# A change to a kernel

A Trainium2 kernel in Tile for eight cores. Each change is traced through the code before it is run; then its result is given, and at the end why.

## The inputs

From the reference program:

~~~python
D_MODEL = 1024
BATCH = 1
SEQ = 2048
DEPTH = 2
GRID_W = 64
CTX_LEN = 256
EPS = 1e-6
POOL_GROUPS = 4
POOL_WINDOWS = (2, 4, 8, 16)
POOL_WIDTH = D_MODEL // 4
POOL_GROUP_DIM = POOL_WIDTH // POOL_GROUPS
HEAD_DIM = 128
N_Q_HEADS = (D_MODEL - POOL_WIDTH) // HEAD_DIM
N_KV_HEADS = 2
ATT_WIDTH = N_Q_HEADS * HEAD_DIM
KV_WIDTH = N_KV_HEADS * HEAD_DIM
Q_BLOCK = 128
ROPE_THETA = 10000.0
ROPE_FREQS = HEAD_DIM // 4
EVEN_SPLITS = (POOL_WIDTH, 2 * POOL_WIDTH, 2 * POOL_WIDTH + ATT_WIDTH,
               2 * POOL_WIDTH + ATT_WIDTH + KV_WIDTH, 2 * POOL_WIDTH + ATT_WIDTH + 2 * KV_WIDTH)
EVEN_IN = 2 * POOL_WIDTH + 2 * ATT_WIDTH + 2 * KV_WIDTH
EVEN_MIX = POOL_WIDTH + ATT_WIDTH
HY_ORDER = 2
HY_WIDTH = 3 * D_MODEL // 4
HY_EMB = 33
HY_BANDS = (HY_EMB - 1) // 2
HY_HIDDEN = 64
HY_DECAY_TARGET = 1e-2
HY_FAST_DECAY = 0.3
HY_SLOW_DECAY = 1.5
FN_WIDTH = D_MODEL - HY_WIDTH
ODD_IN = (HY_ORDER + 2) * HY_WIDTH + 2 * FN_WIDTH
ODD_MIX = HY_WIDTH + FN_WIDTH
~~~

The reference program's inputs, by name, type and shape, before any split over the cores:

~~~text
x: bfloat16 [1, 2048, 1024]
c: bfloat16 [1, 1024]
ctx: bfloat16 [1, 256, 1024]
c_ctx: bfloat16 [1024]
w_mod: bfloat16 [2, 1024, 3072]
b_mod: bfloat16 [2, 3072]
norm_g: bfloat16 [2, 1024]
ev_w_in: bfloat16 [1, 1024, 2560]
ev_w_out: bfloat16 [1, 1024, 1024]
pool_w: bfloat16 [1, 4, 64, 64]
pool_scale: bfloat16 [1, 256]
q_norm_g: bfloat16 [1, 128]
k_norm_g: bfloat16 [1, 128]
od_w_in: bfloat16 [1, 1024, 3584]
od_w_out: bfloat16 [1, 1024, 1024]
hy_conv_w: bfloat16 [1, 3, 2304]
hy_conv_b: bfloat16 [1, 2304]
hy_w1: bfloat16 [1, 33, 64]
hy_b1: bfloat16 [1, 64]
hy_w2: bfloat16 [1, 64, 64]
hy_b2: bfloat16 [1, 64]
hy_w3: bfloat16 [1, 64, 3072]
hy_freq: bfloat16 [1, 64]
hy_skip: bfloat16 [1, 2, 768]
fn_w: bfloat16 [1, 256, 256]
final_g: bfloat16 [1024]
~~~

## The kernel

This version passes the check below. Parts that the changes do not touch are left out, as marked.

~~~python
import math
import numpy as np
import ml_dtypes
import concourse.bass as bass
import concourse.tile as tile
from concourse import mybir
from concourse.libnrt import PhysicalAddress
from concourse.replica_groups import get_dma_mask_from_physical, logical_to_physical_core_id
BF = mybir.dt.bfloat16
FH = mybir.dt.float16
F32 = mybir.dt.float32
ALU = mybir.AluOpType
ACTF = mybir.ActivationFunctionType
AX = mybir.AxisListType
RG = [list(range(8))]
ALLAX = ("core_a", "core_b", "hbm")
NBF = ml_dtypes.bfloat16
DBG = None
def input_shard_spec():
    return {
        "x": (None, ALLAX, None),
        "ctx": (None, ALLAX, None),
        "w_mod": (None, None, ALLAX),
        "b_mod": (None, ALLAX),
    }
# ... lines 26 to 28 left out
    row, col = t // 64, t % 64
# ... lines 30 to 78 left out
    def stage_a(na):
        a = np.arange(na)
        w = np.zeros((na, 32))
        for r in range(32):
            f1 = r if r <= 16 else r - 16
            ph = 2 * np.pi * a * f1 / 32
            w[:, r] = np.cos(ph) if r <= 16 else -np.sin(ph)
        return w
# ... lines 87 to 128 left out
def _filter_consts():
    L = 2048
# ... lines 131 to 150 left out
def _fn_cs():
    k = np.arange(256)
    th = 2 * np.pi * (np.outer(k, k) % 256) / 256
    n = 1.0 / math.sqrt(2048.0 * 256.0)
    return np.stack([np.cos(th) * n, np.sin(th) * n], 1).reshape(256, 512)
def kernel(tc, ins, outs):
    nc = tc.nc
    dbg = DBG
    def inl(name, arr, dt=NBF):
        return nc.inline_tensor(np.ascontiguousarray(np.asarray(arr).astype(dt)), name=name)
# ... lines 161 to 181 left out
    with ExitStack() as st:
# ... lines 183 to 185 left out
        wk = st.enter_context(tc.sbuf_pool(name="work", bufs=2))
        dp = st.enter_context(tc.tile_pool(name="dram", bufs=1, space=bass.MemoryType.DRAM))
        pp = st.enter_context(tc.psum_pool(name="psum", bufs=1))
        def ps(shape, dt=F32, tag="s", name="ps"):
            bufs = {"s": 5, "t": 2, "o": 1}[tag]
            return pp.tile(shape, dt, tag=tag, name=name, bufs=bufs)
        def T(shape, dt=BF, name="t", tag=None, pool=None, **kw):
            return (pool or cp).tile(shape, dt, name=name, tag=tag or name, **kw)
        def RING(shape, name, dt=BF):
            return cp.tile(shape, dt, name=name, tag="ring", bufs=4)
        def BIG(shape, name, dt=BF):
            return cp.tile(shape, dt, name=name, tag="big6", bufs=4)
        def evac(out_ap, in_ap):
            evn[0] += 1
            if evn[0] % 2:
                nc.scalar.copy(out_ap, in_ap)
            else:
                nc.vector.tensor_copy(out_ap, in_ap)
        def dump(name, ap):
            if dbg is not None and name in dbg:
                shape = list(ap.shape)
                d = nc.dram_tensor("dbg_" + name, shape, ap.dtype)
                nc.sync.dma_start(out=d[tuple(slice(None) for _ in shape)], in_=ap)
# ... lines 209 to 218 left out
        emb = wk.tile([33, 2, 2, 256], BF, name="emb", tag="sqj")
# ... lines 220 to 225 left out
        xt = T([128, 2, 1024], name="xt", tag="xt")
# ... lines 227 to 254 left out
        def rpow(out_ap, ss_ap, inv_n, post=1.0):
            p, n = ss_ap.shape
            tmp = wk.tile([128, 16], F32, name="rpt")
            nc.vector.tensor_scalar(tmp[:p, :n], ss_ap, inv_n / (post * post), 1e-6 / (post * post), op0=ALU.mult, op1=ALU.add)
            nc.gpsimd.tensor_tensor(out_ap, tmp[:p, :n], nhalf[:p, :n], op=ALU.pow)
        cth = wk.tile([128, 2, 8], F32, name="cth")
        nc.scalar.activation(cth[:], cc_raw[:], ACTF.Tanh, scale=0.5)
        cth2 = wk.tile([128, 2, 8], F32, name="cth2")
# ... lines 263 to 268 left out
        def modulate_mm(l):
            m_loc = T([2, 384], FH, name="m_loc%d" % l)
            pm = ps([2, 384], tag="t")
            for k in range(8):
                nc.tensor.matmul(pm[:], cc[:, k, :], wm[:, l, k, :], start=(k == 0), stop=False)
            nc.tensor.matmul(pm[:], ones_b[0:1, 0:2], bm[0:1, l, :], start=False, stop=True)
            nc.vector.tensor_copy(m_loc[:], pm[:])
            return m_loc
        def modulate_x(l, m_loc):
            m_all = T([2, 8, 384], FH, name="m_all%d" % l, tag=("bigB", "hkT")[l])
            m_alls[l] = m_all
            with tc.collective(replica_groups=RG, shared_outs=[m_all[:]], sems=1) as c_:
                inc = c_.remote_dma_broadcast_einops(m_all[:], m_loc[:], remote_sem=c_.sems[0], repeat="R p f -> S p R f")
                c_.wait_inc(c_.sems[0], inc, acquire=[m_all[:]])
        def mrow(l, t):
            n0 = t * 128
            return m_alls[l][0:2, n0 // 384, n0 % 384:n0 % 384 + 128]
        def modparams(l):
            pm = ps([128, 16, 2], tag="t")
            for t in range(16):
                nc.tensor.matmul(pm[:, t, :], mrow(l, t), IDH[0:2, 0:2], start=True, stop=True)
            nc.vector.tensor_copy(modp[:, l, 0, :, :], pm[:, 0:8, :])
            sc1 = wk.tile([128, 8, 2], F32, name="sc1")
            nc.vector.tensor_scalar(sc1[:], pm[:, 8:16, :], 1.0, None, op0=ALU.add)
            nc.vector.tensor_tensor(modp[:, l, 1, :, :], sc1[:], prm[:, l * 8:(l + 1) * 8].unsqueeze(2).to_broadcast([128, 8, 2]), op=ALU.mult)
        def gates(l):
            for hh in range(2):
                pm = ps([128, 512], tag="t")
                for t in range(4):
                    nc.tensor.matmul(pm[:, t * 128:(t + 1) * 128], selg[:], mrow(l, 16 + hh * 4 + t), start=True, stop=True)
                nc.scalar.copy(gateb[:, l, hh * 512:(hh + 1) * 512], pm[:])
        m_loc0 = modulate_mm(0)
        sq_junk = wk.tile([128, 1024], BF, name="sqj", tag="sqj")
# ... lines 302 to 330 left out
        IDH = T([128, 128], FH, name="IDH")
        nc.vector.tensor_copy(IDH[:], ID)
        IDF = T([128, 128], F32, name="IDF")
# ... lines 334 to 343 left out
        def u_h2a():
            fpf_ = fpf
            nc.vector.tensor_scalar(fpf_[:, 0:1], prm[:, 92:93], 1.0 / (2 * math.pi), None, op0=ALU.mult)
            nc.vector.tensor_scalar(fpf_[:, 1:3], prm[:, 93:95], fpf_[:, 0:1], None, op0=ALU.mult)
            p1 = ps([128, 256], tag="t")
            for i in range(2):
                for hl in range(2):
                    nc.tensor.matmul(p1[64 * i:64 * (i + 1), :], w1s[:], emb[:, i, hl, :], start=(hl == 0), stop=(hl == 1))
            sin_layer(h1f[:], p1[:], 1)
            nc.vector.tensor_copy(h1h[:], h1f[:])
            nc.vector.tensor_tensor(h1l[:], h1f[:], h1h[:], op=ALU.subtract)
        def u_h2b():
            p2 = ps([128, 256], tag="t")
            for i in range(2):
                sl = slice(64 * i, 64 * (i + 1))
                nc.tensor.matmul(p2[sl, :], w2s[sl, :], h1h[sl, :], start=True, stop=False)
                nc.tensor.matmul(p2[sl, :], w2s[sl, :], h1l[sl, :], start=False, stop=True)
            sin_layer(h2l[:], p2[:], 2)
        fpf = T([128, 4], F32, name="fpf")
        MAGIC = 12582912.0
        def sin_layer(out_t, pmm, bcol):
            u = wk.tile([128, 256], F32, name="fu", tag="sth")
            nc.vector.tensor_scalar(u[:], pmm, fpf[:, 0:1], fpf[:, bcol:bcol + 1], op0=ALU.mult, op1=ALU.add)
            r = wk.tile([128, 256], F32, name="fr", tag="tg")
            nc.vector.tensor_scalar(r[:], u[:], MAGIC, None, op0=ALU.add)
            nc.vector.scalar_tensor_tensor(u[:], r[:], MAGIC, u[:], op0=ALU.subtract, op1=ALU.subtract)
            nc.scalar.activation(out_t, u[:], ACTF.Sin, scale=-6.2831850)
        h1f = wk.tile([128, 256], F32, name="h1f", tag="tg")
# ... lines 372 to 405 left out
        KV = T([128, 1092], FH, name="KV", tag="KV")
# ... lines 407 to 413 left out
        for h in range(2):
# ... lines 415 to 418 left out
            kb = wk.tile([128, 288], FH, name="qb", tag="qb")
            nc.scalar.copy(kb[:], pk[:])
            sq = wk.tile([128, 288], BF, name="qsq", tag="qsq")
            nc.scalar.activation(sq[:], pk[:], ACTF.Square)
            kbs.append(kb)
            sqs.append(sq)
        def vproj(t, c0, n, out_ap, eng):
            m = 128 if t < 2 else 32
            pv = ps([128, 256], tag="t")
            for k in range(8):
                nc.tensor.matmul(pv[0:m, :], hT[:, k, t * 128:t * 128 + m], Wkv[:, k, c0:c0 + 256], start=(k == 0), stop=(k == 7))
            nc.scalar.copy(out_ap, pv[0:m, :].rearrange("p (h c) -> p h c", h=2) if len(out_ap.shape) == 3 else pv[0:m, :])
        vproj(0, 256, 256, KVv[:, 0, :, 0:128], 0)
        for h in range(2):
# ... lines 433 to 437 left out
            t1 = wk.tile([128, 288], F32, name="qt1", tag="qt1")
            nc.vector.tensor_tensor(t1[:], pks[h][:], Ct[:, 1, :], op=ALU.mult)
            t2 = wk.tile([128, 288], F32, name="qt2", tag="qt2")
# ... lines 441 to 446 left out
        hkd = [dp.tile([96, 4096], BF, name="hkd%d" % o) for o in range(2)]
        nrm = T([96, 2, 4], F32, name="nrm")
        skt = T([96, 2], F32, name="skt")
        hks = {}
# ... lines 451 to 454 left out
        def hk_mm(o, i, ch):
            if (o, i) not in hks:
                if o:
                    both = T([96, 2, 2048], name="hk1", tag="x1")
                    hks[1, 0], hks[1, 1] = both[:, 0, :], both[:, 1, :]
                else:
                    hks[o, i] = BIG([96, 2048], "hk")
            p3 = ps([96, 512], tag="t")
            nc.tensor.matmul(p3[:], w3s[64 * i:64 * (i + 1), o, :], h2a[64 * i:64 * (i + 1), ch * 2:(ch + 1) * 2, :].rearrange("p a b -> p (a b)"), start=True, stop=True)
            dst = hks[o, i][:, ch * 512:(ch + 1) * 512]
            if o and ch % 2 and not (i and ch == 3):
                hp = wk.tile([96, 512], BF, name="hp", tag="sth")
                nc.scalar.copy(hp[:], p3[:])
                nc.gpsimd.tensor_tensor(dst, hp[:], decay[:, i, ch * 512:(ch + 1) * 512], op=ALU.mult)
            else:
                nc.vector.tensor_tensor(dst, p3[:], decay[:, i, ch * 512:(ch + 1) * 512], op=ALU.mult)
        def hk_abs(o, i, c2):
            hj = wk.tile([96, 1024], BF, name="hj", tag="sqj")
            nc.scalar.activation(hj[:], hks[o, i][:, c2 * 1024:(c2 + 1) * 1024], ACTF.Abs, accum_out=nrm[:, o, i * 2 + c2:i * 2 + c2 + 1])
        hk_absu = [(o, i, c2) for o in range(2) for i in range(2) for c2 in range(2)]
        def hk_fin(o):
            nr = wk.tile([96, 4], F32, name="nr")
            nc.vector.reduce_sum(nr[:, 0:1], nrm[:, o, :], axis=AX.X)
            nc.vector.tensor_scalar(nr[:, 1:2], nr[:, 0:1], 1e-6, None, op0=ALU.add)
            nc.vector.reciprocal(nr[:, 2:3], nr[:, 1:2])
            k0 = wk.tile([96, 1], F32, name="k0")
            nc.vector.scalar_tensor_tensor(k0[:], hks[o, 0][:, 0:1], nr[:, 2:3], skt[:, o:o + 1], op0=ALU.mult, op1=ALU.add)
            for i in range(2):
                nc.vector.tensor_scalar(hks[o, i][:], hks[o, i][:], nr[:, 2:3], None, op0=ALU.mult)
            nc.vector.tensor_copy(hks[o, 0][:, 0:1], k0[:])
            nc.vector.memset(hks[o, 1][:, 0:1], 0.0)
            for i in range(2):
                sync.dma_start(out=hkd[o][:, i * 2048:(i + 1) * 2048], in_=hks[o, i][:])
        hk_units = [(o, i, ch) for o in range(2) for i in range(2) for ch in range(4)]
        vproj(1, 256, 256, KVv[:, 1, :, 0:128], 0)
        hk_mm(*hk_units[0])
        cv = T([32, 2, 129], FH, name="cv")
        nc.vector.memset(cv[:, :, 128:129], 1.0)
        vproj(2, 256, 256, cv[:, :, 0:128], 0)
        hk_mm(*hk_units[1])
        ed_in = dp.tile([48, 258], FH, name="ed_in")
        ed_out = dp.tile([8, 48, 258], FH, name="ed_out")
# ... lines 497 to 499 left out
        vproj(0, 512, 256, av[:, 0, 0:256], 0)
        hk_mm(*hk_units[2])
        hk_abs(*hk_absu[0])
        sync.dma_start(out=ed_in[32:40, :], in_=av[0:8, 0, :])
# ... lines 504 to 509 left out
        vproj(1, 512, 256, av[:, 1, 0:256], 0)
        hk_mm(*hk_units[3])
        sync.dma_start(out=ed_in[40:48, :], in_=av[120:128, 1, :])
        dump("KV", KV[:])
        dump("av", av[:])
        KVa = T([128, 8, 1092], FH, name="KVa", tag="bigB")
        gates(0)
        edv = ed_out[:, :, :].rearrange("r a b -> (r a b)")
# ... lines 518 to 527 left out
        def q_rest(h, pk, kb, sq):
            pr = ps([128, 256])
            nc.tensor.matmul(pr[:], rotg[:, 0, :], kb[:, 0:256], start=True, stop=True)
            for t in range(2):
                nc.tensor.matmul(qss[:, h * 2 + t:h * 2 + t + 1], sq[:, t * 128:(t + 1) * 128], ones_b[:, 0:1], start=True, stop=True)
            t1 = wk.tile([128, 288], F32, name="qt1", tag="qt1")
            nc.vector.tensor_tensor(t1[:, 0:256], pk[:], Ct[:, 0, 0:256], op=ALU.mult)
            t2 = wk.tile([128, 288], F32, name="qt2", tag="qt2")
            nc.vector.tensor_tensor(t2[:, 0:256], pr[:], cs[:, 1, 0:256], op=ALU.mult)
            nc.vector.tensor_tensor(qT[:, h, :], t1[:, 0:256], t2[:, 0:256], op=ALU.add)
        for h in range(6):
# ... lines 539 to 541 left out
            kb = wk.tile([128, 288], FH, name="qb", tag="qb")
            nc.scalar.copy(kb[:, 0:256], pk[:])
            sq = wk.tile([128, 288], BF, name="qsq", tag="qsq")
# ... lines 545 to 559 left out
        CV = T([128, 2, 258], FH, name="CV")
# ... lines 561 to 573 left out
        def silu2(out_ap, in_ps, n, tag):
            th = wk.tile([128, 512], F32, name="sth", tag="sth")
            nc.scalar.activation(th[:, 0:n], in_ps, ACTF.Tanh, scale=0.5)
            nc.vector.scalar_tensor_tensor(out_ap, th[:, 0:n], 1.0, in_ps, op0=ALU.add, op1=ALU.mult)
        def kslice(h, b):
            if b < 4:
                return [(i * 256, KVa[:, 2 * b + i, h * 288:h * 288 + 256]) for i in range(2)]
            return [(0, KVa[:, :, h * 288 + 256:h * 288 + 288])]
        def vtile(h, kt):
            if kt < 16:
                c0 = 576 + (kt % 2) * 258 + h * 129
                return KVa[:, kt // 2, c0:c0 + 129]
            return CV[:, kt - 16, h * 129:(h + 1) * 129]
        bg = T([128, 2, 768], name="bg", tag="bg")
        ag = T([128, 2, 256], name="ag")
        yT = T([128, 8, 256], FH, name="yT", tag="yT")
        psc = T([128, 2], F32, name="psc")
        nc.vector.tensor_scalar(psc[:], prm[:, 88:90], 0.5, None, op0=ALU.mult)
        def silu_pair(out_ap, pv_ap, n):
            th = wk.tile([128, 512], F32, name="sth", tag="sth")
            nc.scalar.activation(th[:, 0:n], pv_ap, ACTF.Tanh, scale=0.5)
            yield
            nc.vector.scalar_tensor_tensor(out_ap, th[:, 0:n], 1.0, pv_ap, op0=ALU.add, op1=ALU.mult)
        def u_bg(t, c0, c1, tag="t"):
            pv = ps([128, 512], tag=tag)
            for k in range(8):
                nc.tensor.matmul(pv[:, 0:c1 - c0], hT[:, k, t * 128:(t + 1) * 128], Wb[:, k, c0:c1], start=(k == 0), stop=(k == 7))
            yield
            yield from silu_pair(bg[:, t, c0:c1], pv[:, 0:c1 - c0], c1 - c0)
        def u_ag(g):
            pv = ps([128, 256], tag="t")
            for k in range(8):
                nc.tensor.matmul(pv[:], wap[:, k * 256 + g * 128:k * 256 + (g + 1) * 128], hT[:, k, 0:256], start=(k == 0), stop=(k == 7))
            yield
            yield from silu_pair(ag[:, g, :], pv[:], 256)
        def u_pool(cg):
            pd = ps([128, 256], tag="t")
            for gi in range(2):
                g = cg * 2 + gi
                for t in range(3):
                    lh = av[:, t, g * 64:(g + 1) * 64] if t < 2 else halo[:, g * 64:(g + 1) * 64]
                    nc.tensor.matmul(pd[gi * 64:(gi + 1) * 64, :], lh, plb[:, g, t, :], start=(t == 0), stop=(t == 2))
            yield
            dT = wk.tile([128, 256], FH, name="dT", tag="qb")
            nc.scalar.copy(dT[:], pd[:])
            yield
            py = ps([128, 256], tag="t")
            nc.tensor.matmul(py[:], pw[:, cg, :], dT[:], start=True, stop=True)
            nc.vector.scalar_tensor_tensor(yT[:, cg, :], py[:], psc[:, cg:cg + 1], ag[:, cg, :], op0=ALU.mult, op1=ALU.mult)
        def u_gate(l, hh):
            pm = ps([128, 512], tag="t")
            for t in range(4):
                nc.tensor.matmul(pm[:, t * 128:(t + 1) * 128], selg[:], mrow(l, 16 + hh * 4 + t), start=True, stop=True)
            yield
            nc.scalar.activation(gateb[:, l, hh * 512:(hh + 1) * 512], pm[:], ACTF.Copy, scale=0.5)
        def u_modp(l):
            yield
            yield
            modparams(l)
        def drain(g):
            for _ in g:
                pass
        pre = [u_bg(t, c0, c1, "s") for t in range(2) for (c0, c1) in ((0, 512), (512, 768))]
        for n_, g in enumerate(pre):
            next(g)
            hk_mm(*hk_units[10 + n_])
            next(g)
            next(g, None)
            if n_ in (1, 3):
                hk_abs(*hk_absu[4 + n_ // 2])
            if n_ == 0:
                hk_fin(0)
        FM = T([128, 2, 512], name="FM")
        def u_fm(ko):
            pf = ps([128, 512], tag="t")
            for half in range(2):
                for k in range(2):
                    nc.tensor.matmul(pf[:, half * 256:(half + 1) * 256], fcs[:, k, half * 256 + ko * 128:half * 256 + (ko + 1) * 128], fw[:, k, :], start=(k == 0), stop=(k == 1))
            yield
            nc.scalar.copy(FM[:, ko, :], pf[:])
        w1v = ins["od_w_in"][0, :, :].rearrange("(k p) n -> p k n", p=128)
        W1 = {}
        def ldw1(nm, c0, c1):
            W1[nm] = RING([128, 8, c1 - c0], "W1" + nm)
            nc.sync.dma_start(out=W1[nm][:], in_=w1v[:, :, c0:c1])
        hkT = {}
        def ld_hkT(o):
            hkT[o] = T([128, 24, 128], name="hkT", tag="hkT")
            sync.dma_start(out=hkT[o][:], in_=hkd[o][:, :].rearrange("(q c) (a b) -> (c a) q b", c=4, b=128))
        M = ps([128, 512], tag="o")
        yball = T([128, 2, 6, 128], FH, name="yball")
        def att_mm(h, q, b):
            sb = ps([128, 512] if b < 4 else [128, 256])
            for (o, kap) in kslice(h // 3, b):
                nc.tensor.matmul(sb[:, o:o + 256], qT[:, h, q * 128:(q + 1) * 128], kap, start=True, stop=True)
            return sb
        class Step:
            pass
        def att_max(s_, b):
            n = 512 if b < 4 else 256
            nc.vector.reduce_max(s_.mx5[:, b:b + 1], s_.S[b][:, 0:n], axis=AX.X)
        def att_bias(s_):
            hq = s_.h * 2 + s_.q
            s_.mx = wk.tile([128, 8], F32, name="mx")
            nc.vector.tensor_scalar(s_.mx[:, 0:5], s_.mx5[:, 0:5], nrq[:, hq:hq + 1], 3.0e38, op0=ALU.mult, op1=ALU.min, accum_out=s_.mx[:, 5:6])
        def att_exp(s_, b):
            hq = s_.h * 2 + s_.q
            if b == 0:
                s_.P = BIG([128, 2304], "P", FH)
            n = 512 if b < 4 else 256
            nc.scalar.activation(s_.P[:, b * 512:b * 512 + n], s_.S[b][:, 0:n], ACTF.Exp, bias=s_.mx[:, 5:6], scale=rq[:, hq:hq + 1])
        def new_step(h, q):
            s_ = Step()
            s_.h, s_.q, s_.S = h, q, {}
            s_.mx5 = wk.tile([128, 8], F32, name="mx5")
            return s_
        def att_T(s_, g3):
            if g3 == 0:
                s_.PT = BIG([128, 18, 128], "PT", FH)
            pt = ps([128, 6, 128], FH, tag="t")
            for i in range(6):
                kt = g3 * 6 + i
                nc.tensor.transpose(pt[:, i, :], s_.P[:, kt * 128:(kt + 1) * 128], IDH[:])
            return pt
        def att_pv(s_, c):
            if s_ is not None:
                if c == 0:
                    s_.po = M[:, (s_.h % 2) * 256:(s_.h % 2) * 256 + 129]
                for kt in range(c * 6, c * 6 + 6):
                    nc.tensor.matmul(s_.po[:, 0:129], s_.PT[:, kt, :], vtile(s_.h // 3, kt), start=(kt == 0), stop=(kt == 17))
        def att_recip(s_):
            s_.li = wk.tile([128, 1], F32, name="li")
            nc.vector.reciprocal(s_.li[:], s_.po[:, 128:129])
        def att_norm(s_):
            nc.vector.scalar_tensor_tensor(yball[:, s_.q, s_.h, :], s_.po[:, 0:128], s_.li[:], bg[:, s_.q, s_.h * 128:(s_.h + 1) * 128], op0=ALU.mult, op1=ALU.mult)
        def att_yT(q, h0, h1):
            pt = ps([128, h1 - h0, 128], FH, tag="t")
            for h in range(h0, h1):
                nc.tensor.transpose(pt[:, h - h0, :], yball[:, q, h, :], IDH[:])
            nc.vector.tensor_scalar(yT[:, 2 + h0:2 + h1, q * 128:(q + 1) * 128], pt[:], 0.5, None, op0=ALU.mult)
        def u_yT(q, h0, h1):
            att_yT(q, h0, h1)
            yield
        def u_wo(q, hh, n2):
            c0 = hh * 512 + n2 * 256
            pw_ = ps([128, 256], tag="t")
            for k in range(8):
                nc.tensor.matmul(pw_[:], yT[:, k, q * 128:(q + 1) * 128], wo0[hh][:, k, n2 * 256:(n2 + 1) * 256], start=(k == 0), stop=(k == 7))
            nc.vector.tensor_tensor(x1[:, q, c0:c0 + 256], pw_[:], xt[:, q, c0:c0 + 256], op=ALU.add)
            yield
        steps = [(h, q) for q in range(2) for h in range(6)]
        def u_hk(*us):
            for u_ in us:
                hk_mm(*u_)
            yield
        def u_hkabs(n_):
            yield
            hk_abs(*hk_absu[n_])
            yield
        def u_hkfin():
            yield
            yield
            hk_fin(1)
        fill = {0: [u_hk(hk_units[14]), u_hkabs(6)], 1: [u_hk(hk_units[15])], 2: [u_ag(0), u_hkabs(7)], 3: [u_ag(1), u_hkfin()], 4: [u_pool(0), u_modp(1)], 5: [u_pool(1), u_fm(0)], 6: [u_gate(1, 0), u_fm(1)], 7: [u_yT(0, 0, 6), u_gate(1, 1)],
                8: [u_wo(0, 0, 0)], 9: [u_wo(0, 0, 1)], 10: [u_wo(0, 1, 0)], 11: [u_yT(1, 0, 4), u_wo(0, 1, 1)]}
        cur = new_step(*steps[0])
        for b in range(5):
            cur.S[b] = att_mm(cur.h, cur.q, b)
            att_max(cur, b)
        nc.vector.tensor_scalar(nrq[:], rq[:], -1.0, None, op0=ALU.mult)
        att_bias(cur)
        ml1 = modulate_mm(1)
        modulate_x(1, ml1)
        prev = None
        nxt = new_step(*steps[1])
        x1 = None
        wap = RING([128, 5120], "wap")
        sync.dma_start(out=wap[:, 0:2048].rearrange("p (k n) -> p k n", k=8), in_=w0v[:, :, 256:512])
        plb = wap[:, 2048:5120].rearrange("p (a b c) -> p a b c", a=4, b=3)
        sync.dma_start(out=wap[:, 2048:5120], in_=d_pool[bass.ds(pid, 1), :, :].rearrange("o p f -> (o p) f"))
        FB = T([128, 17, 3, 128], name="FB")
        sync.dma_start(out=FB[:].rearrange("p a b c -> p (a b c)"), in_=d_fb[:, :])
        wov = ins["ev_w_out"][0, :, :].rearrange("(k p) n -> p k n", p=128)
        wo0 = []
        for hh in range(2):
            w_ = RING([128, 8, 512], "wo0")
            sync.dma_start(out=w_[:], in_=wov[:, :, hh * 512:(hh + 1) * 512])
            wo0.append(w_)
        fcs = T([128, 2, 512], name="fcs", tag="cxt")
        sync.dma_start(out=fcs[:], in_=d_fcs[:, :].rearrange("(k p) n -> p k n", p=128))
        fw = T([128, 2, 256], name="fw", tag="uF")
        sync.dma_start(out=fw[:], in_=ins["fn_w"][0, :, :].rearrange("(k p) n -> p k n", p=128))
        for i_ in range(len(steps)):
            fl = fill.get(i_, [])
            if i_ == 0:
                ldw1("v", 0, 768)
            if i_ == 2:
                for hh in range(2):
                    nc.gpsimd.tensor_tensor(wo0[hh][:], wo0[hh][:], gateb[:, 0, hh * 512:(hh + 1) * 512].unsqueeze(1).to_broadcast([128, 8, 512]), op=ALU.mult)
            if i_ == 4:
                ldw1("f", 3072, 3584)
            if i_ == 7:
                x1 = T([128, 2, 1024], F32, name="x1")
            if i_ == 8:
                ld_hkT(0)
            def phase(fl):
                for f in fl:
                    next(f, None)
            if i_ == 0:
                phase(fl)
            def smm(b):
                if nxt:
                    nxt.S[b] = att_mm(nxt.h, nxt.q, b)
            def smax(b):
                if nxt:
                    att_max(nxt, b)
            att_exp(cur, 0)
            smm(0)
            smax(0)
            att_pv(prev, 2)
            phase(fl)
            att_exp(cur, 1)
            smm(1)
            smax(1)
            p0 = att_T(cur, 0)
            phase(fl)
            att_exp(cur, 2)
            smm(2)
            smax(2)
            p1 = att_T(cur, 1)
            att_exp(cur, 3)
            smm(3)
            smax(3)
            att_exp(cur, 4)
            smm(4)
            smax(4)
            if nxt:
                att_bias(nxt)
            nc.scalar.copy(cur.PT[:, 0:6, :], p0[:])
            nc.scalar.copy(cur.PT[:, 6:12, :], p1[:])
            p2 = att_T(cur, 2)
            if prev is not None:
                att_recip(prev)
            nc.vector.tensor_copy(cur.PT[:, 12:18, :], p2[:])
            if prev is not None:
                att_norm(prev)
            att_pv(cur, 0)
            att_pv(cur, 1)
            phase(fill.get(i_ + 1, []))
            prev = cur
            cur = nxt
            nxt = new_step(*steps[i_ + 2]) if i_ + 2 < len(steps) else None
        Kf = T([128, 17, 2, 192], name="Kf", tag="Kf")
        Yk = {}
        def kf_a(o, g4, eng):
            if g4 == 0:
                Yk[o] = BIG([128, 32, 96], "Yk")
            py = ps([128, 4, 4, 32], tag="t")
            for i in range(4):
                nc.tensor.matmul(py[:, i, :, :].rearrange("p c r -> p (c r)"), hkT[o][:, g4 * 4 + i, :], FA32, start=True, stop=True)
            eng(Yk[o][:, :, g4 * 16:(g4 + 1) * 16].rearrange("p r c -> p c r"), py[:].rearrange("p q c r -> p (q c) r"))
        def kf_b(o, i, eng):
            fs = [f for f in (i * 2, i * 2 + 1) if f < 17]
            pz = ps([128, 2, 2, 96], tag="t")
            for n_, f1 in enumerate(fs):
                dftb(nc, pz[:, n_, :, :], Yk[o], FB, f1)
            eng(Kf[:, fs[0]:fs[0] + len(fs), :, o * 96:(o + 1) * 96], pz[:, 0:len(fs)])
        ss1 = T([128, 4], F32, name="ss1")
        rs1 = T([128, 2], F32, name="rs1")
        xn1 = T([128, 2, 1024], FH, name="xn1", tag="bigB")
        hT1 = T([128, 8, 258], FH, name="hT1", tag="hT")
        def sq1(q, hh):
            sqj = wk.tile([128, 512], BF, name="sqj1", tag="sqj")
            nc.scalar.activation(sqj[:], x1[:, q, hh * 512:(hh + 1) * 512], ACTF.Square, scale=1.0 / 32, accum_out=ss1[:, q * 2 + hh:q * 2 + hh + 1])
        def rms1(q):
            tmp = wk.tile([128, 1], F32, name="rmt")
            nc.vector.tensor_scalar(tmp[:], ss1[:, q * 2:q * 2 + 1], ss1[:, q * 2 + 1:q * 2 + 2], 1e-6, op0=ALU.add, op1=ALU.add)
            nc.gpsimd.tensor_tensor(rs1[:, q:q + 1], tmp[:], nhalf[:, 0:1], op=ALU.pow)
        def norm1(q):
            nc.vector.tensor_scalar(xn1[:, q, 0:512], x1[:, q, 0:512], rs1[:, q:q + 1], None, op0=ALU.mult)
            nc.scalar.activation(xn1[:, q, 512:1024], x1[:, q, 512:1024], ACTF.Copy, scale=rs1[:, q:q + 1])
        def tr1(q):
            pt = [ps([128, 4, 128], FH) for _ in range(2)]
            for k in range(8):
                nc.tensor.transpose(pt[k % 2][:, k // 2, :], xn1[:, q, k * 128:(k + 1) * 128], IDH[:])
            return pt
        def ev1(q, pt):
            for k in range(8):
                dst = hT1[:, k, 1 + q * 128:129 + q * 128]
                if k % 2:
                    nc.scalar.activation(dst, pt[1][:, k // 2, :], ACTF.Identity, bias=modp[:, 1, 0, k, 0:1], scale=modp[:, 1, 1, k, 0:1])
                else:
                    nc.vector.tensor_scalar(dst, pt[0][:, k // 2, :], modp[:, 1, 1, k, 0:1], modp[:, 1, 0, k, 0:1], op0=ALU.mult, op1=ALU.add)
        def wo_q1(hh):
            pw_ = ps([128, 512])
            for k in range(8):
                nc.tensor.matmul(pw_[:], yT[:, k, 128:256], wo0[hh][:, k, :], start=(k == 0), stop=(k == 7))
            return pw_
        att_pv(prev, 2)
        att_recip(prev)
        att_norm(prev)
        sq1(0, 0)
        sq1(0, 1)
        kf_a(0, 0, nc.scalar.copy)
        kf_a(0, 1, nc.scalar.copy)
        att_yT(1, 4, 6)
        dump("yT", yT[:])
        rms1(0)
        norm1(0)
        for hh in range(2):
            pw_ = wo_q1(hh)
            if hh == 0:
                pt0 = tr1(0)
            nc.vector.tensor_tensor(x1[:, 1, hh * 512:(hh + 1) * 512], pw_[:], xt[:, 1, hh * 512:(hh + 1) * 512], op=ALU.add)
            sq1(1, hh)
            if hh == 0:
                ev1(0, pt0)
        rms1(1)
        kf_a(0, 2, nc.vector.tensor_copy)
        kf_a(0, 3, nc.scalar.copy)
        dump("x1", x1[:])
        norm1(1)
        Ee = T([8, 2, 1024], FH, name="Ee", tag="yT")
        with tc.collective(replica_groups=RG, shared_outs=[Ee[:]], sems=1) as c_:
            i1 = c_.remote_dma_broadcast_einops(Ee[:, 0, :], xn1[0:1, 0, :], remote_sem=c_.sems[0], repeat="R p d -> S (R p) d")
            i2 = c_.remote_dma_broadcast_einops(Ee[:, 1, :], xn1[127:128, 1, :], remote_sem=c_.sems[0], repeat="R p d -> S (R p) d")
            c_.wait_inc(c_.sems[0], i1 + i2, acquire=[Ee[:]])
        for nm, c0 in (("x1", 768), ("x2", 1536)):
            W1[nm] = RING([128, 8, 768], "W1" + nm)
            nc.gpsimd.memset(W1[nm][0:1, 0, 0:1], 0.0)
            sync.dma_start(out=W1[nm][:], in_=w1v[:, :, c0:c0 + 768])
        kf_a(0, 4, nc.vector.tensor_copy)
        pt1 = tr1(1)
        ev1(1, pt1)
        kf_a(0, 5, nc.vector.tensor_copy)
        ld_hkT(1)
        def proj(nm, col, lo, hi):
            p_ = ps([128, 258])
            for k in range(8):
                nc.tensor.matmul(p_[:, 0:hi - lo], W1[nm][:, k, col:col + 128], hT1[:, k, lo:hi], start=(k == 0), stop=(k == 7))
            return p_
        Fd = dp.tile([64, 2048], BF, name="Fd")
        def a2a(src, nj, dst):
            dview = dst[:, :].rearrange("(j i) t -> j i t", i=16)
            with tc.collective(replica_groups=RG, shared_outs=[dview], sems=1) as c_:
                i1 = c_.remote_dma_broadcast_einops(dview, src, remote_sem=c_.sems[0], rearrange="R (S i) j t -> S j i (R t)", sizes={"S": 8, "i": 16, "R": 8})
                c_.wait_inc(c_.sems[0], i1, acquire=[dview])
        def conv_blk(U, g, j):
            p_ = proj(("v", "x1", "x2")[g], j * 128, 0, 258)
            jj = g * 6 + j
            t1 = wk.tile([128, 256], F32, name="cv1", tag="qt1")
            nc.scalar.activation(t1[:], p_[:, 1:257], ACTF.Identity, bias=prm[:, 70 + jj:71 + jj], scale=prm[:, 34 + jj:35 + jj])
            t2 = wk.tile([128, 256], F32, name="cv2", tag="qt2")
            nc.vector.scalar_tensor_tensor(t2[:], p_[:, 0:256], prm[:, 16 + jj:17 + jj], t1[:], op0=ALU.mult, op1=ALU.add)
            nc.vector.scalar_tensor_tensor(U[:, j, :], p_[:, 2:258], prm[:, 52 + jj:53 + jj], t2[:], op0=ALU.mult, op1=ALU.add)
        def conv_x(U, g, release=()):
            D = dp.tile([96, 2048], BF, name="D%d" % g)
# ... lines 931 to 936 left out
            Z = T([128, 12, 128], name="Z%d" % g, tag=("cs", "Ct", "kk_t")[g])
            def load(eng):
                eng.dma_start(out=Z[:], in_=D[:, :].rearrange("(q c) (a b) -> (c a) q b", c=8, b=128))
# ... lines 940 to 945 left out
        PQ = T([128, 4, 256], name="PQ", tag="KV")
        def gblk(j):
            p_ = proj("g", j * 128, 1, 257) if j < 6 else proj("f", 256 + (j - 6) * 128, 1, 257)
            silu2(gt[:, j, :], p_[:, 0:256], 256, "g1")
# ... lines 950 to 964 left out
        e1 = wk.tile([128, 8, 2], F32, name="e1")
        nc.vector.tensor_tensor(e1[:], pe[:], modp[:, 1, 1, :, 0:1].to_broadcast([128, 8, 2]), op=ALU.mult)
        e2 = wk.tile([128, 8, 2], F32, name="e2")
# ... lines 968 to 974 left out
        IB = T([128, 17, 3, 128], name="IB", tag="bigB")
        sync.dma_start(out=IB[:].rearrange("p a b c -> p (a b c)"), in_=d_ib[:, :])
        W1["g"] = RING([128, 8, 768], "W1g")
        GB = RING([128, 16, 3, 128], "GB")
# ... lines 979 to 989 left out
        def conv_a(Y, z, g2, eng):
            py = ps([128, 2, 8, 32])
            for i in range(2):
                nc.tensor.matmul(py[:, i, :, :].rearrange("p c r -> p (c r)"), z[:, g2 * 2 + i, :], FA16, start=True, stop=True)
            engs[eng](Y[:, :, g2 * 16:(g2 + 1) * 16].rearrange("p r c -> p c r"), py[:].rearrange("p q c r -> p (q c) r"))
        Us.append(T([128, 6, 256], name="U2", tag="qT"))
        Y = BIG([128, 32, 96], "Y")
# ... lines 997 to 1003 left out
        for hh in range(2):
            sync.dma_start(out=wo1[hh][:], in_=ins["od_w_out"][0, :, :].rearrange("(k p) n -> p k n", p=128)[:, :, hh * 512:(hh + 1) * 512])
        ld_x2(sync)
        YF = BIG([128, 16, 64], "YF")
        OF = BIG([32, 128, 16], "OF")
# ... lines 1009 to 1011 left out
        def four_a(g4):
            py = ps([128, 4, 8, 16])
            for i in range(4):
                nc.tensor.matmul(py[:, i, :, :].rearrange("p c r -> p (c r)"), Fin[:, g4 * 4 + i, :], FG, start=True, stop=True)
            nc.scalar.copy(YF[:, :, g4 * 32:(g4 + 1) * 32].rearrange("p r c -> p c r"), py[:].rearrange("p q c r -> p (q c) r"))
# ... lines 1017 to 1033 left out
        def conv_b(Y, i):
            fs = pairs[i]
            pz = ps([128, 2, 2, 96])
            for n_, f1 in enumerate(fs):
                dftb(nc, pz[:, n_, :, :], Y, FB, f1)
            zb = cw[:, i % 4]
            nc.scalar.copy(zb[:, 0:len(fs)], pz[:, 0:len(fs)])
            return zb
        def conv_mul(o, i, zb, between):
            fs = pairs[i]
            nf = len(fs)
            Ko = Kf[:, fs[0]:fs[0] + nf, :, o * 96:(o + 1) * 96]
            A = wk.tile([128, 2, 2, 96], BF, name="pA", tag="qsq")
            nc.vector.tensor_tensor(A[:, 0:nf], zb[:, 0:nf, 0:1, :].to_broadcast([128, nf, 2, 96]), Ko, op=ALU.mult)
            Pp = between() if between else None
            B = wk.tile([128, 2, 2, 96], BF, name="pB", tag="qt1")
            nc.vector.tensor_tensor(B[:, 0:nf], zb[:, 0:nf, 1:2, :].to_broadcast([128, nf, 2, 96]), Ko, op=ALU.mult)
            return (A, B), Pp
        def conv_add(o, i, AB):
            A, B = AB
            nf = len(pairs[i])
            Pp = cw[:, 4 + i % 4]
            nc.vector.tensor_tensor(Pp[:, 0:nf, 0, :], A[:, 0:nf, 0, :], B[:, 0:nf, 1, :], op=ALU.subtract)
            nc.gpsimd.tensor_tensor(Pp[:, 0:nf, 1, :], A[:, 0:nf, 1, :], B[:, 0:nf, 0, :], op=ALU.add)
            return Pp
        def conv_c(Pp, i):
            fs = pairs[i]
            pu = ps([128, 2, 2, 96])
            for n_, f1 in enumerate(fs):
                nc.tensor.matmul(pu[:, n_, 0, :], IB[:, f1, 0, :], Pp[:, n_, 0, :], start=True, stop=False)
                nc.tensor.matmul(pu[:, n_, 0, :], IB[:, f1, 2, :], Pp[:, n_, 1, :], start=False, stop=True)
                if 1 <= f1 <= 15:
                    nc.tensor.matmul(pu[:, n_, 1, :], IB[:, f1, 0, :], Pp[:, n_, 1, :], start=True, stop=False)
                    nc.tensor.matmul(pu[:, n_, 1, :], IB[:, f1, 1, :], Pp[:, n_, 0, :], start=False, stop=True)
            return pu
        def conv_u(U, pu, i):
            fs = pairs[i]
            f0, nf = fs[0], len(fs)
            if 1 <= i <= 7:
                nc.scalar.copy(U[:].rearrange("p c (h r) -> p r h c", h=2)[:, f0:f0 + nf], pu[:, 0:nf])
            else:
                nc.scalar.copy(U[:, :, f0:f0 + nf].rearrange("p c r -> p r c"), pu[:, 0:nf, 0, :])
                if i == 0:
                    nc.scalar.copy(U[:, :, 17], pu[:, 1, 1, :])
        fall1a = RING([128, 4, 1024], "fall1a")
        def scale_wo1(hh):
            nc.gpsimd.tensor_tensor(wo1[hh][:], wo1[hh][:], gateb[:, 1, hh * 512:(hh + 1) * 512].unsqueeze(1).to_broadcast([128, 8, 512]), op=ALU.mult)
        four = [lambda f4=f4: four_b(f4) for f4 in range(4)]
        zn1 = T([128, 12, 128], name="zn1", tag="cs")
        for o in range(2):
            U = BIG([128, 96, 32], "Uu")
# ... lines 1085 to 1107 left out
            UT = BIG([128, 24, 128], "UT")
            def trU(g8):
                for hf in range(2):
                    pt = ps([128, 4, 128], BF, tag="ts"[hf])
                    for i in range(4):
                        q = g8 * 8 + hf * 4 + i
                        nc.tensor.transpose(pt[:, i, :], U[:, q * 4:(q + 1) * 4, :].rearrange("p c r -> p (c r)"), ID)
                    (nc.vector.tensor_copy, nc.scalar.copy)[hf](UT[:, g8 * 8 + hf * 4:g8 * 8 + hf * 4 + 4, :], pt[:])
# ... lines 1116 to 1119 left out
            if o == 0:
                Y = BIG([128, 32, 96], "Y")
# ... lines 1122 to 1160 left out
        def wo1_mm(q, hh, ks):
            if (q, hh) not in pws:
                pws[q, hh] = ps([128, 512])
            for k in ks:
                nc.tensor.matmul(pws[q, hh][:], yT1[:, k, q * 128:(q + 1) * 128], wo1[hh][:, k, :], start=(k == 6), stop=(k == 5))
        for hh in range(2):
# ... lines 1167 to 1178 left out
        def x2_half(q, hh):
            sl = slice(hh * 512, (hh + 1) * 512)
            nc.vector.tensor_tensor(x2s[q][:, sl], pws[q, hh][:], x1[:, q, sl], op=ALU.add)
            sqj = wk.tile([128, 512], BF, name="sqj2", tag="sqj")
            nc.scalar.activation(sqj[:], x2s[q][:, sl], ACTF.Square, scale=1.0 / 32, accum_out=ss2[:, q * 2 + hh:q * 2 + hh + 1])
        def xg_half(q, hh):
            sl = slice(hh * 512, (hh + 1) * 512)
            nc.vector.tensor_tensor(xgs[q][:, sl], x2s[q][:, sl], fgb[:, sl], op=ALU.mult)
        def rms(q):
            tmp = wk.tile([128, 1], F32, name="rmt")
            nc.vector.tensor_scalar(tmp[:], ss2[:, q * 2:q * 2 + 1], ss2[:, q * 2 + 1:q * 2 + 2], 1e-6, op0=ALU.add, op1=ALU.add)
            nc.gpsimd.tensor_tensor(rs2[:, q:q + 1], tmp[:], nhalf[:, 0:1], op=ALU.pow)
        def fin_norm(q):
            nc.vector.tensor_scalar(fins[q][:, 0:512], xgs[q][:, 0:512], rs2[:, q:q + 1], None, op0=ALU.mult)
            nc.scalar.activation(fins[q][:, 512:1024], xgs[q][:, 512:1024], ACTF.Copy, scale=rs2[:, q:q + 1])
# ... lines 1194 to 1235 left out
def dftb(nc, pz, Y, FB, f1):
    has_im = 1 <= f1 <= 15
    nc.tensor.matmul(pz[:, 0, :], FB[:, f1, 0, :], Y[:, f1, :], start=True, stop=not has_im)
    if has_im:
        nc.tensor.matmul(pz[:, 0, :], FB[:, f1, 1, :], Y[:, 16 + f1, :], start=False, stop=True)
        nc.tensor.matmul(pz[:, 1, :], FB[:, f1, 0, :], Y[:, 16 + f1, :], start=True, stop=False)
    nc.tensor.matmul(pz[:, 1, :], FB[:, f1, 2, :], Y[:, f1, :], start=not has_im, stop=True)
~~~

## The check

Each version is built for the chip and then run in the instruction-level simulator with its race detector on. The run must end, and the outputs must be finite and agree with the reference within bounds. A version can fail by a data race, a semaphore race, a deadlock, NaN or inf, wrong values, a read of memory that it has not written, or a refusal by the build. The simulator fills memory that was never written with NaN and refuses most reads of bytes that still belong to an earlier tile. Tile gives a tile its slot at its first write; tiles of one tag take their slots in the order in which the code first writes them, while other ready work may be reordered; a deadlock over slots is found when the kernel is built. The race detector takes semaphore waits and drains, with what follows from them, as order. Queue order serves between TensorE's matmuls and transposes, except in the row-tile case below; on another engine it does not order a compute instruction's write after an earlier compute instruction's read, whatever the distance. It also counts as data races, when nothing orders them, two engines on one PSUM bank and 32-partition quadrant, reads included; two matmuls from different row tiles of one tiling mode into one bank and quadrant; and two Pool instructions in which different Q7 cores both read or both write the same 16 partitions, the cores being counted from each operand's start partition. A wait on an engine's compute instruction covers its earlier compute instructions. Most reads of SBUF or PSUM bytes last written under another tensor's name are refused, padding included.

## Change 1, to the kernel above

~~~diff
--- before.py
+++ after.py
@@ -480,9 +480,9 @@
             k0 = wk.tile([96, 1], F32, name="k0")
             nc.vector.scalar_tensor_tensor(k0[:], hks[o, 0][:, 0:1], nr[:, 2:3], skt[:, o:o + 1], op0=ALU.mult, op1=ALU.add)
             for i in range(2):
-                nc.vector.tensor_scalar(hks[o, i][:], hks[o, i][:], nr[:, 2:3], None, op0=ALU.mult)
-            nc.vector.tensor_copy(hks[o, 0][:, 0:1], k0[:])
-            nc.vector.memset(hks[o, 1][:, 0:1], 0.0)
+                (nc.gpsimd if o else nc.vector).tensor_scalar(hks[o, i][:], hks[o, i][:], nr[:, 2:3], None, op0=ALU.mult)
+            (nc.gpsimd if o else nc.vector).tensor_copy(hks[o, 0][:, 0:1], k0[:])
+            (nc.gpsimd if o else nc.vector).memset(hks[o, 1][:, 0:1], 0.0)
             for i in range(2):
                 sync.dma_start(out=hkd[o][:, i * 2048:(i + 1) * 2048], in_=hks[o, i][:])
         hk_units = [(o, i, ch) for o in range(2) for i in range(2) for ch in range(4)]
@@ -606,7 +606,8 @@
                 nc.tensor.matmul(pv[:], wap[:, k * 256 + g * 128:k * 256 + (g + 1) * 128], hT[:, k, 0:256], start=(k == 0), stop=(k == 7))
             yield
             yield from silu_pair(ag[:, g, :], pv[:], 256)
-        def u_pool(cg):
+        dTs = {}
+        def u_pool_a(cg):
             pd = ps([128, 256], tag="t")
             for gi in range(2):
                 g = cg * 2 + gi
@@ -616,10 +617,13 @@
             yield
             dT = wk.tile([128, 256], FH, name="dT", tag="qb")
             nc.scalar.copy(dT[:], pd[:])
-            yield
+            dTs[cg] = dT
+        def u_pool_b(cg):
+            dT = dTs[cg]
             py = ps([128, 256], tag="t")
             nc.tensor.matmul(py[:], pw[:, cg, :], dT[:], start=True, stop=True)
             nc.vector.scalar_tensor_tensor(yT[:, cg, :], py[:], psc[:, cg:cg + 1], ag[:, cg, :], op0=ALU.mult, op1=ALU.mult)
+            yield
         def u_gate(l, hh):
             pm = ps([128, 512], tag="t")
             for t in range(4):
@@ -627,9 +631,8 @@
             yield
             nc.scalar.activation(gateb[:, l, hh * 512:(hh + 1) * 512], pm[:], ACTF.Copy, scale=0.5)
         def u_modp(l):
-            yield
-            yield
             modparams(l)
+            yield
         def drain(g):
             for _ in g:
                 pass
@@ -698,7 +701,7 @@
         def att_pv(s_, c):
             if s_ is not None:
                 if c == 0:
-                    s_.po = M[:, (s_.h % 2) * 256:(s_.h % 2) * 256 + 129]
+                    s_.po = M
                 for kt in range(c * 6, c * 6 + 6):
                     nc.tensor.matmul(s_.po[:, 0:129], s_.PT[:, kt, :], vtile(s_.h // 3, kt), start=(kt == 0), stop=(kt == 17))
         def att_recip(s_):
@@ -731,11 +734,11 @@
             hk_abs(*hk_absu[n_])
             yield
         def u_hkfin():
-            yield
-            yield
             hk_fin(1)
-        fill = {0: [u_hk(hk_units[14]), u_hkabs(6)], 1: [u_hk(hk_units[15])], 2: [u_ag(0), u_hkabs(7)], 3: [u_ag(1), u_hkfin()], 4: [u_pool(0), u_modp(1)], 5: [u_pool(1), u_fm(0)], 6: [u_gate(1, 0), u_fm(1)], 7: [u_yT(0, 0, 6), u_gate(1, 1)],
-                8: [u_wo(0, 0, 0)], 9: [u_wo(0, 0, 1)], 10: [u_wo(0, 1, 0)], 11: [u_yT(1, 0, 4), u_wo(0, 1, 1)]}
+            yield
+        fill = {0: [u_hk(hk_units[14])], 1: [u_hk(hk_units[15]), u_hkabs(6)], 2: [u_ag(0)], 3: [u_ag(1), u_hkabs(7)], 4: [u_hkfin(), u_pool_a(0)],
+                5: [u_pool_b(0), u_pool_a(1)], 6: [u_pool_b(1), u_modp(1)], 7: [u_yT(0, 0, 6), u_wo(0, 0, 0)], 8: [u_wo(0, 0, 1), u_gate(1, 0)],
+                9: [u_wo(0, 1, 0), u_gate(1, 1)], 10: [u_wo(0, 1, 1)], 11: [u_yT(1, 0, 4)]}
         cur = new_step(*steps[0])
         for b in range(5):
             cur.S[b] = att_mm(cur.h, cur.q, b)
@@ -772,9 +775,9 @@
                     nc.gpsimd.tensor_tensor(wo0[hh][:], wo0[hh][:], gateb[:, 0, hh * 512:(hh + 1) * 512].unsqueeze(1).to_broadcast([128, 8, 512]), op=ALU.mult)
             if i_ == 4:
                 ldw1("f", 3072, 3584)
-            if i_ == 7:
+            if i_ == 6:
                 x1 = T([128, 2, 1024], F32, name="x1")
-            if i_ == 8:
+            if i_ == 10:
                 ld_hkT(0)
             def phase(fl):
                 for f in fl:
@@ -787,10 +790,12 @@
             def smax(b):
                 if nxt:
                     att_max(nxt, b)
+            if nxt is None:
+                break
             att_exp(cur, 0)
             smm(0)
             smax(0)
-            att_pv(prev, 2)
+            att_pv(prev, 0)
             phase(fl)
             att_exp(cur, 1)
             smm(1)
@@ -800,15 +805,16 @@
             att_exp(cur, 2)
             smm(2)
             smax(2)
-            p1 = att_T(cur, 1)
+            att_pv(prev, 1)
             att_exp(cur, 3)
             smm(3)
             smax(3)
+            p1 = att_T(cur, 1)
             att_exp(cur, 4)
             smm(4)
             smax(4)
-            if nxt:
-                att_bias(nxt)
+            att_bias(nxt)
+            att_pv(prev, 2)
             nc.scalar.copy(cur.PT[:, 0:6, :], p0[:])
             nc.scalar.copy(cur.PT[:, 6:12, :], p1[:])
             p2 = att_T(cur, 2)
@@ -817,8 +823,6 @@
             nc.vector.tensor_copy(cur.PT[:, 12:18, :], p2[:])
             if prev is not None:
                 att_norm(prev)
-            att_pv(cur, 0)
-            att_pv(cur, 1)
             phase(fill.get(i_ + 1, []))
             prev = cur
             cur = nxt
@@ -838,16 +842,18 @@
             for n_, f1 in enumerate(fs):
                 dftb(nc, pz[:, n_, :, :], Yk[o], FB, f1)
             eng(Kf[:, fs[0]:fs[0] + len(fs), :, o * 96:(o + 1) * 96], pz[:, 0:len(fs)])
-        ss1 = T([128, 4], F32, name="ss1")
+        ss1 = T([128, 6], F32, name="ss1")
         rs1 = T([128, 2], F32, name="rs1")
-        xn1 = T([128, 2, 1024], FH, name="xn1", tag="bigB")
         hT1 = T([128, 8, 258], FH, name="hT1", tag="hT")
-        def sq1(q, hh):
+        def sq1(q, c0, c1, col):
             sqj = wk.tile([128, 512], BF, name="sqj1", tag="sqj")
-            nc.scalar.activation(sqj[:], x1[:, q, hh * 512:(hh + 1) * 512], ACTF.Square, scale=1.0 / 32, accum_out=ss1[:, q * 2 + hh:q * 2 + hh + 1])
-        def rms1(q):
+            nc.scalar.activation(sqj[:, 0:c1 - c0], x1[:, q, c0:c1], ACTF.Square, scale=1.0 / 32, accum_out=ss1[:, col:col + 1])
+        def sq1_v(q, c0, c1, col):
+            sqj = wk.tile([128, 512], BF, name="sqj1", tag="sqj")
+            nc.vector.scalar_tensor_tensor(sqj[:, 0:c1 - c0], x1[:, q, c0:c1], 1.0 / 1024, x1[:, q, c0:c1], op0=ALU.mult, op1=ALU.mult, accum_out=ss1[:, col:col + 1])
+        def rms1(q, a_, b_, eps):
             tmp = wk.tile([128, 1], F32, name="rmt")
-            nc.vector.tensor_scalar(tmp[:], ss1[:, q * 2:q * 2 + 1], ss1[:, q * 2 + 1:q * 2 + 2], 1e-6, op0=ALU.add, op1=ALU.add)
+            nc.vector.tensor_scalar(tmp[:], ss1[:, a_:a_ + 1], ss1[:, b_:b_ + 1], eps, op0=ALU.add, op1=ALU.add)
             nc.gpsimd.tensor_tensor(rs1[:, q:q + 1], tmp[:], nhalf[:, 0:1], op=ALU.pow)
         def norm1(q):
             nc.vector.tensor_scalar(xn1[:, q, 0:512], x1[:, q, 0:512], rs1[:, q:q + 1], None, op0=ALU.mult)
@@ -864,35 +870,65 @@
                     nc.scalar.activation(dst, pt[1][:, k // 2, :], ACTF.Identity, bias=modp[:, 1, 0, k, 0:1], scale=modp[:, 1, 1, k, 0:1])
                 else:
                     nc.vector.tensor_scalar(dst, pt[0][:, k // 2, :], modp[:, 1, 1, k, 0:1], modp[:, 1, 0, k, 0:1], op0=ALU.mult, op1=ALU.add)
-        def wo_q1(hh):
-            pw_ = ps([128, 512])
-            for k in range(8):
-                nc.tensor.matmul(pw_[:], yT[:, k, 128:256], wo0[hh][:, k, :], start=(k == 0), stop=(k == 7))
-            return pw_
+        pwq = [None, None]
+        def wo_q1(hh, k0, k1, c0=0, c1=512):
+            if pwq[hh] is None:
+                pwq[hh] = ps([128, 512])
+            for k in range(k0, k1):
+                nc.tensor.matmul(pwq[hh][:, c0:c1], yT[:, k, 128:256], wo0[hh][:, k, c0:c1], start=(k == 0), stop=(k == 7))
+        def x1_q1(hh, c0, c1):
+            nc.vector.tensor_tensor(x1[:, 1, hh * 512 + c0:hh * 512 + c1], pwq[hh][:, c0:c1], xt[:, 1, hh * 512 + c0:hh * 512 + c1], op=ALU.add)
+        att_exp(cur, 0)
+        att_exp(cur, 1)
+        att_exp(cur, 2)
+        att_exp(cur, 3)
+        att_exp(cur, 4)
+        sq1_v(0, 0, 512, 0)
+        sq1_v(0, 512, 1024, 1)
+        rms1(0, 0, 1, 1e-6)
+        att_pv(prev, 0)
+        att_pv(prev, 1)
+        p0 = att_T(cur, 0)
+        nc.vector.tensor_copy(cur.PT[:, 0:6, :], p0[:])
         att_pv(prev, 2)
+        p1 = att_T(cur, 1)
         att_recip(prev)
+        nc.vector.tensor_copy(cur.PT[:, 6:12, :], p1[:])
         att_norm(prev)
-        sq1(0, 0)
-        sq1(0, 1)
+        xn1 = BIG([128, 2, 1024], "xn1", FH)
+        nc.vector.tensor_scalar(xn1[:, 0, 0:512], x1[:, 0, 0:512], rs1[:, 0:1], None, op0=ALU.mult)
+        nc.scalar.activation(xn1[:, 0, 512:1024], x1[:, 0, 512:1024], ACTF.Copy, scale=rs1[:, 0:1])
+        wo_q1(0, 0, 6)
+        p2 = att_T(cur, 2)
+        nc.vector.tensor_copy(cur.PT[:, 12:18, :], p2[:])
+        for c in range(3):
+            att_pv(cur, c)
+        att_yT(1, 4, 5)
+        att_recip(cur)
+        att_norm(cur)
+        wo_q1(1, 0, 6)
+        att_yT(1, 5, 6)
+        pt0 = tr1(0)
+        wo_q1(0, 6, 8)
+        x1_q1(0, 0, 512)
+        wo_q1(1, 6, 8)
+        x1_q1(1, 0, 256)
+        x1_q1(1, 256, 512)
+        sq1(1, 0, 512, 2)
+        sq1(1, 512, 768, 3)
+        sq1(1, 768, 1024, 4)
+        nc.vector.tensor_scalar(ss1[:, 5:6], ss1[:, 2:3], ss1[:, 3:4], 1e-6, op0=ALU.add, op1=ALU.add)
+        rms1(1, 4, 5, 0.0)
+        dump("yT", yT[:])
+        ev1(0, pt0)
         kf_a(0, 0, nc.scalar.copy)
-        kf_a(0, 1, nc.scalar.copy)
-        att_yT(1, 4, 6)
-        dump("yT", yT[:])
-        rms1(0)
-        norm1(0)
-        for hh in range(2):
-            pw_ = wo_q1(hh)
-            if hh == 0:
-                pt0 = tr1(0)
-            nc.vector.tensor_tensor(x1[:, 1, hh * 512:(hh + 1) * 512], pw_[:], xt[:, 1, hh * 512:(hh + 1) * 512], op=ALU.add)
-            sq1(1, hh)
-            if hh == 0:
-                ev1(0, pt0)
-        rms1(1)
+        kf_a(0, 1, nc.vector.tensor_copy)
+        dump("x1", x1[:])
+        norm1(1)
+        drain(u_fm(0))
+        drain(u_fm(1))
         kf_a(0, 2, nc.vector.tensor_copy)
         kf_a(0, 3, nc.scalar.copy)
-        dump("x1", x1[:])
-        norm1(1)
         Ee = T([8, 2, 1024], FH, name="Ee", tag="yT")
         with tc.collective(replica_groups=RG, shared_outs=[Ee[:]], sems=1) as c_:
             i1 = c_.remote_dma_broadcast_einops(Ee[:, 0, :], xn1[0:1, 0, :], remote_sem=c_.sems[0], repeat="R p d -> S (R p) d")
~~~

### Trace

**1. The diff, hunk by hunk.**
- hk_fin: for o=1 the two scalings, the column copy and the memset move to Pool (tag "x1").
- u_pool becomes u_pool_a and u_pool_b, joined by `dTs` (tags "t", "qb").
- u_modp and u_hkfin lose their leading yields.
- att_pv: `s_.po = M`, always columns 0 to 128 of bank "o".
- The fill table is rewritten. x1 is named at i_=6, ld_hkT(0) at i_=10.
- The loop breaks at i_=11. All three att_pv chunks of a step run one iteration later, and p1 moves after smax(3).
- ss1 grows to six columns. xn1 leaves "bigB" for the four "big6" slots. sq1, rms1 and wo_q1 change, and sq1_v and x1_q1 are new.
- The tail is rewritten for steps 10 and 11, and u_fm moves there.

**2. hk_fin(1) on Pool.** Operands are SBUF [96, 2048] bf16, a [96,1] fp32 scalar and column 0. None is PSUM, which Pool cannot touch. All start at partition 0, so each core keeps its own 16 partitions. nr and k0 come from VectorE, and Tile supplies the cross-engine waits. k0 reads `hks[o, 0][:, 0:1]` before the scaling, and that write-after-read is tracked too.

**3. Are all hk1 pieces written before hk_fin(1)?** Each fill list gets one `next` at the end of iteration i-1 and two in iteration i. Units 10 to 13 run in `pre`, 14 at i_=0 and 15 at the end of i_=0. u_hkabs(6) = (1,1,0) needs units 12 and 13 and runs in i_=1. u_hkabs(7) = (1,1,1) needs 14 and 15 and runs in the second phase of i_=3. hk_fin(1) follows at the end of i_=3, so every nrm column has a writer.

x1 shares tag "x1" with hk1. Its first write, u_wo(0,0,0), comes at the end of i_=6, after `x1 = T(...)` and after hk1's output DMAs. No wait points backwards.

**4. Pool units.** u_ag(0) has its three nexts by i_=2 and u_ag(1) by i_=3. u_pool_a(0) writes pd at the end of i_=3, and its second next in i_=4 fills dTs[0]. u_pool_b(0) reads it at the end of i_=4, then u_pool_a(1) starts. dTs[1] is set in i_=5 and read at its end. Two "qb" buffers suffice.

W1f reuses wap's ring slot while plb is still read at the end of i_=4 by u_pool_a(1). Can that close a cycle? The load merely waits for those matmuls, which need nothing from W1f; the last reader sits where it sat before.

**5. modparams and gates.** modparams(1) runs at the end of i_=5, u_gate(1,0) starts at the end of i_=7 and u_gate(1,1) at the end of i_=8. Both gates finish by i_=9. These are m_all1's last printed readers, and m_all1 holds tag "hkT". ld_hkT(0) is named at i_=10, after all of them.

**6. Tag "t", two slots.** At the end of i_=1, u_ag(0) takes one slot. In i_=2, p0 takes the other; the third phase's multiply frees the first, and p1 then takes it. p2 needs p0's slot, and `nc.scalar.copy(cur.PT[:, 0:6, :], p0[:])` precedes it. In i_=5, pd is copied in the second phase, before p0. In i_=8 the gate tile is likewise copied before p0. In the tail p0, p1 and p2 each have a copy behind them. No tile needs a slot whose release lies later.

**7. Bank "o".** Every step now writes M[:, 0:129] with start at kt=0. Is an earlier result lost? In iteration i, att_pv(prev, 0..2), att_recip(prev) and att_norm(prev) all come before the next step's att_pv(…, 0). Tile orders the VectorE reads against the TensorE rewrite. The Trainium skill's PSUM page says a first matmul clears the whole bank's written-bits; only one group is open here, so this does no harm. The indices `s_.po[:, 0:128]` and `[:, 128:129]` still fit.

**8. yT coverage.** At the end of i_=6 prev is step 5, already normalised, so u_yT(0,0,6) has heads 0 to 5. At the end of i_=10 prev is step 9, so u_yT(1,0,4) has heads 0 to 3; it needs only the one next that fill[11] gets. wo_q1(0,0,6) reads yT rows 0 to 5: the pools and heads 0 to 3. Head 4 follows att_norm(prev) for step 10, head 5 follows att_norm(cur), and both precede the k=6,7 matmuls. The four u_wo units cover all 1024 columns of x1[:,0] before sq1_v.

**9. The break.** At i_=10, nxt is step 11, so smm and att_bias fill its scores and bias. Then prev is 10, cur is 11 and nxt is None. At i_=11 the loop leaves before any att_exp, and the tail does exponents 0 to 4, the transposes and both steps' products. Nothing of step 11 is missing or doubled.

**10. "big6", four slots.** The order is …, P10, PT10, P11, PT11, xn1, Yk. P10's last reader is att_T(10, 2) in i_=10, so xn1's predecessors need at most three slots. Yk gets PT10's slot, free after att_pv(prev, 2). xn1 takes 4096 bytes; Yk already needs 6144. xn1's last printed readers are the Ee broadcast and tr1(1), with no later big6 tile as their input. Both halves have writers: row 0 inline, row 1 in norm1(1), before the broadcast.

**11. Tag "s", five slots.** The five scores of step 11 are freed by the exponents. pwq[0], pwq[1] and two tiles of tr1(0) make four, each in its own bank, so the interleaved accumulation groups do not clear each other's bits. x1_q1 frees the pwq pair before tr1(1).

**12. Statistics.** For q=1, ss1[5] = ss1[2] + ss1[3] + 1e-6, and rms1 adds ss1[4] and 0.0: the same sum over 512+256+256 columns. For q=0, sq1_v multiplies x·(1/1024)·x into a bf16 scratch with accum_out in fp32. Which operation accumulates? In att_bias, `accum_out` on tensor_scalar reduces with op1=min. If scalar_tensor_tensor reduced with op1=mult, rs1 would be wrong and values would fail. The Trainium skill's VectorE page allows an accumulator output but does not say which operation this instruction uses. No printed line settles it; a sum is the natural reading. Both SBUF inputs start in the same quadrant, so that hazard is absent.

**13. FM.** fcs and fw were loaded before the loop, and no printed tile takes "cxt" or "uF" before the drains. FM's readers lie in omitted lines. conv_x and four_b are partly left out and unchanged by the diff.

**14. Weighing.** Slots, ordering and indices all close. The riskiest new accesses are xn1 in big6, closed by P10's last transpose, and the accumulation in sq1_v, which stays open as the only route to wrong values. The forecast is a pass.

Verdict before the run: it passes the check (chance of passing: 77 in 100).

### Result

The version passed the check.

## Why change 1 passed

A near version deadlocked:

~~~text
concourse.bass_interp.DeadlockException: Deadlock detected!
Tile xn1_1799 (needed by I-1853, InstActivation from kernel.py::900) is waiting for a slot of tag 'bigB' of pool 'const' (bufs=1); all of that tag's slots are held by KVa_491.
If the tiles on a line above must be live at the same time, raise bufs= for their tag or give some of them another tag.
Core 0, ins I-1868, InstTensorCopy from kernel.py::903 deadlocked waiting for instruction I-1852, InstTensorScalarPtr from kernel.py::899 to start in instruction I-1868
Core 0, ins I-1881, InstMatmult from kernel.py::706 deadlocked waiting for instruction I-1868, InstTensorCopy from kernel.py::903 to complete in instruction I-1881
[cut]
~~~

From that version to this one:

~~~diff
--- before.py
+++ after.py
@@ -845,5 +845,4 @@
         ss1 = T([128, 6], F32, name="ss1")
         rs1 = T([128, 2], F32, name="rs1")
-        xn1 = T([128, 2, 1024], FH, name="xn1", tag="bigB")
         hT1 = T([128, 8, 258], FH, name="hT1", tag="hT")
         def sq1(q, c0, c1, col):
@@ -897,4 +896,5 @@
         nc.vector.tensor_copy(cur.PT[:, 6:12, :], p1[:])
         att_norm(prev)
+        xn1 = BIG([128, 2, 1024], "xn1", FH)
         nc.vector.tensor_scalar(xn1[:, 0, 0:512], x1[:, 0, 0:512], rs1[:, 0:1], None, op0=ALU.mult)
         nc.scalar.activation(xn1[:, 0, 512:1024], x1[:, 0, 512:1024], ACTF.Copy, scale=rs1[:, 0:1])
@@ -912,7 +912,6 @@
         wo_q1(0, 6, 8)
         x1_q1(0, 0, 512)
-        wo_q1(1, 6, 8, 0, 256)
+        wo_q1(1, 6, 8)
         x1_q1(1, 0, 256)
-        wo_q1(1, 6, 8, 256, 512)
         x1_q1(1, 256, 512)
         sq1(1, 0, 512, 2)
~~~

The fragile place is the early write of `xn1`. The tail scales `x1[:, 0]` into it before step 11's last transposes are copied and before `att_pv(cur, c)` runs. Those products still read KVa through `vtile`, and KVa holds tag "bigB".

The near version put `xn1` under "bigB", where the message gives bufs=1, "all of that tag's slots are held by KVa_491". Its message shows the loop. I-1853, the activation writing `xn1`, waits for that slot. I-1868, the `cur.PT[:, 12:18, :]` copy (line 903, counted from the diff's line numbers), waits for I-1852 to start, the first `xn1` scaling (line 899), ahead of it on VectorE. Matmul I-1881 is the one in `att_pv` (line 706); it waits for I-1868, so it belongs to `att_pv(cur, 2)`, which reads that copy. KVa cannot be released until those products finish, so nothing moves.

`xn1 = BIG([128, 2, 1024], "xn1", FH)` cuts it. Tag "big6" has four slots. At that write PT10, P11 and PT11 need at most three. P10's last reader is `att_T(cur, 2)` in i_=10, earlier in the code. The slot therefore frees without any product of step 11.

The deciding rule, a slot at first write and a cycle found at build, comes from the check's terms and the message. The near build gives no program, so no chip is involved.

The trace in hindsight. The forecast was right. Step 10 decided it: three live big6 tiles, and P10 released by step 10's own last transposes. It did not spell out that "bigB" would have waited on KVa's readers in `att_pv(cur, c)`.

Step 3 is false in its count of nexts: list 0 gets all three in i_=0, and list 11 gets only one, as step 8 says. Neither changes the outcome. Its "second phase of i_=3" for u_hkabs(7) holds if a list's phases are counted, as in step 6, from the one at the end of the iteration before. The unit's first next comes at the end of i_=2, so `hk_abs` runs at the first of the two `phase(fl)` calls in i_=3, after unit 15 and before `hk_fin(1)`. Step 1's "one iteration later" is a move for chunks 0 and 1 only: chunk 2 already ran in the next iteration.

Step 12's accumulation was a guess; the pass agrees with a sum within the check's bounds. Step 13 leaned on left-out readers of FM; the pass covers them in the simulator. On the chip: not run.

To carry over. When a tile's first write moves ahead of other work, find the last readers of the tile holding its slot. Check that none of them depends on an instruction queued behind that write.
